# A change to a kernel

A Trainium2 kernel in raw Bass. Each change is traced through the code before it is run; then its result is given, and at the end why.

## The inputs

From the reference program:

~~~python
D_MODEL = 1024
BATCH = 1
SEQ = 256
DEPTH = 2
HEAD_DIM = 64
N_Q_HEADS = 8
N_KV_HEADS = 2
GQA_GROUP = N_Q_HEADS // N_KV_HEADS
ATTN_WIDTH = N_Q_HEADS * HEAD_DIM
KV_WIDTH = N_KV_HEADS * HEAD_DIM
QKV_COLS = ATTN_WIDTH + 2 * KV_WIDTH
CONV_WIDTH = D_MODEL - ATTN_WIDTH
IN_COLS = QKV_COLS + 3 * CONV_WIDTH
D_FF = 2752
BLOCK = 128
WINDOW = 128
N_BUCKETS = 32
MAX_DISTANCE = 128
GRID_W = 64
ROPE_THETA = 10000.0
SHORT_K = 3
HYENA_EMB = 33
HYENA_FILTER_WIDTH = 64
HYENA_MIN_DECAY = math.log(1e-2) / 0.3
HYENA_MAX_DECAY = math.log(1e-2) / 1.5
EPS = 1e-6
NEG_INF = -1e30
N_EVEN = (DEPTH + 1) // 2
N_ODD = DEPTH // 2
DEPTH_2 = 1
MEM_LEN = 256
LRU_WIDTH = 512
LRU_BLOCKS = 8
LRU_BLOCK = LRU_WIDTH // LRU_BLOCKS
CONV_WIDTH_2 = 4
LRU_C = 8.0
MLA_HEADS = 8
QK_NOPE = 64
QK_ROPE = 32
QK_HEAD = QK_NOPE + QK_ROPE
V_DIM = 64
Q_LORA = 256
KV_LORA = 128
MLA_WIDTH = MLA_HEADS * V_DIM
Q_BLOCK = 128
MIX_WIDTH = LRU_WIDTH + MLA_WIDTH
OFF_Y = LRU_WIDTH
MEM_HEADS = 4
def setup_inputs(seed=0):
    out = dict(first_inputs(seed))
    for name, value in second_inputs(seed + 1).items():
        if name != "x":
            out[name + "_2"] = value
    return out
def setup_inputs(seed=0):
    import zlib
    import numpy as np
    out = dict(_drawn_inputs(seed))
    spreads = {}
    factors = {'rel_table': 3.23,
     'norm_g': 3.282,
     'a_qk_g': 8.0,
     'a_sink': 8.0,
     'b_conv_b': 7.248,
     'c_qk_g': 8.0,
     'd_conv_b': 4.168,
     'd_f_b1': 4.389,
     'd_f_b2': 4.673,
     'd_f_b3': 3.906,
     'd_f_freq': 7.364,
     'lru_b_a_2': 64.0,
     'lru_b_i_2': 64.0,
     'q_a_norm_2': 2.679,
     'mla_q_norm_2': 3.827,
     'mla_k_norm_2': 2.885,
     'mem_attn_norm_2': 8.0,
     'mem_norm_2': 8.0,
     'mem_q_norm_2': 8.0,
     'mem_k_norm_2': 8.0,
     'ffn_conv_b_2': 64.0,
     'lru_conv_b_2': 3.65,
     'lru_out_norm_2': 4.334,
     'mla_out_norm_2': 4.944,
     'ffn_norm_2': 8.0}
    for name, (base, spread) in spreads.items():
        noise = np.random.default_rng([zlib.crc32(name.encode()), seed]).standard_normal(out[name].shape)
        drawn = base * np.exp(spread * noise) if base else spread * noise
        out[name] = __import__('jax').numpy.asarray(drawn.astype(out[name].dtype))
    for name, factor in factors.items():
        out[name] = (out[name] * factor).astype(out[name].dtype)
    return out
~~~

## The kernel

This version passes the check below. Parts that the changes do not touch are left out, as marked.

~~~python
import math
import numpy as np
import concourse.bass as bass
from concourse import mybir
ACT = mybir.ActivationFunctionType
ALU = mybir.AluOpType
AXX = mybir.AxisListType.X
F32 = mybir.dt.float32
F32R = mybir.dt.float32r
I32 = mybir.dt.int32
P = 128
S = 256
D = 1024
KD = D // P
HD = 64
NFF = 22
UNIT = 8 * P
ITEM = 3 * UNIT
MOD_ROWS = ITEM // D
# ... lines 20 to 26 stand in the diff
EPS = 1e-6
MAGIC = 1.5 * 2.0 ** 23
TWO_PI = (6.28125, 0.0019350051879882812, 2 * math.pi - 6.28125 - 0.0019350051879882812)
# ... lines 30 to 33 left out
    at, out = 0, {}
# ... lines 35 to 38 left out
PARAM, N_PARAM = columns([
    ("b_mod", 144), ("norm_g", 48), ("a_qg", 1), ("a_kg", 1), ("c_qg", 1), ("c_kg", 1),
    ("sink", 8), ("bconv_w", 12), ("bconv_b", 4), ("dconv_w", 36), ("dconv_b", 12), ("skip", 4),
    ("f_b", 3), ("f_freq", 1), ("attn_norm", 8), ("lconv_w", 32), ("lconv_b", 8), ("l_ba", 8),
# ... lines 43 to 57 stand in the diff
    ffns, rows = {}, {}
    for f, (a, b, late) in enumerate([(HEAD_MODS, 20, 1), (22, 34, 1), (34, 46, 0), (46, 48, 2)]):
        n = b - a
        ffns[f] = {(k * (NFF - 1)) // n: a + k for k in range(n)}
# ... lines 62 to 68 stand in the diff
            rows.setdefault(("win0", j - 2 + r), []).append((i, r))
# ... lines 70 to 79 stand in the diff
            units.extend((n, ("ffn", f, c), UNIT * k) for k, n in enumerate(names))
            if c in MODS_OF.get(f, {}):
                items.append((("mod", MODS_OF[f][c]), ITEM))
            if (f, c) == (3, 16):
                items.append((("lru", 0), 2048))
    def proj(name, n):
        for k in range(0, n, 3):
            items.append(((name, k // 3), min(3, n - k) * UNIT))
# ... lines 88 to 99 left out
    items.insert(len(items) - 2, (("mla", 0), 2 * 768 + 2 * 256 + 512 + 512))
# ... lines 101 to 103 left out
    memory_values(1, 3)
    proj("wmq", 4)
    proj("wmo", 4)
# ... lines 107 to 113 stand in the diff
UNIT_AT = {name: i for i, (name, _, _) in enumerate(UNITS)}
WIN0_ORDER = list(range(7)) + [k + c for c in range(4) for k in (11, 15, 7)]
WIN1_ORDER = list(range(7)) + [k + c for c in range(4) for k in (11, 15)] + list(range(7, 11))
# ... lines 117 to 120 left out
class Signals:
    def __init__(self, nc, known):
        self.nc, self.known, self.now, self.sems, self.found = nc, known, {}, {}, {}
    def sem(self, family):
        if family not in self.sems:
            self.sems[family] = self.nc.alloc_semaphore(family)
        return self.sems[family]
    def mark(self, family, *key, n=1):
        self.now[family] = self.now.get(family, 0) + n
        assert (family, key) not in self.found, (family, key)
        self.found[family, key] = self.now[family]
        return self.sem(family), n
    def at(self, family, *key):
        if self.known is not None:
            return self.sem(family), self.known[family, key]
        return self.sem(family), 1
def build(nc, stream, param_d, const_d, bias_d, filter_d, x_d, mem_d, pos_d, c_d, out_d, known):
    sig = Signals(nc, known)
    mark, at = sig.mark, sig.at
# ... lines 140 to 142 left out
    WH = sb("WH", PARTS * UNIT, F32R)
    WL = sb("WL", PARTS * UNIT, F32R)
    par, con = sb("par", N_PARAM), sb("con", N_CONST)
    def chunks(name, n, dt=F32):
        return sb(name, n * S, dt)[:, :].rearrange("p (c t) -> p c t", t=S)
    X = chunks("X", KD)
    XH, XL = chunks("XH", KD, F32R), chunks("XL", KD, F32R)
    MH, ML = chunks("MH", KD, F32R), chunks("ML", KD, F32R)
    SQ = chunks("SQ", KD)
    kf_mix = sb("kf_mix", 2 * 2 * 512 + KD * S)[:, :]
# ... lines 153 to 155 left out
    PR = sb("PR", NPROJ * PW)[:, :].rearrange("p (c t) -> p c t", t=PW)
    pr_flat = PR.rearrange("p c t -> p (c t)")
    scr = sb("scr", 2 * ITEM)
    knorm, cond = sb("knorm", 8), sb("cond", D)
    modv = sb("modv", 144)
    adav = sb("adav", 2 * 3 * 16)[:, :].rearrange("p (i k c) -> p i k c", k=2, c=8)
    SG, GH, GL = chunks("SG", 2), chunks("GH", 2, F32R), chunks("GL", 2, F32R)
    hstd = sb("hstd", S)
    att = sb("att", ITEM)
# ... lines 165 to 169 left out
    tmp = chunks("tmp", 2)
    G32 = tmp[:, 1, :]
    mrope = chunks("mrope", 2)
    rel_line_d = nc.dram_tensor("rel_line", [8, 512], F32)
    bank = [nc.alloc_psum_tensor(f"bank{b}", [P, 512], F32)[:, :] for b in range(8)]
    def halves(name):
# ... lines 176 to 181 stand in the diff
    line = kf_flat[0:8, N_BIAS:N_BIAS + 512]
    posi = kf_flat[:, N_BIAS + 512:N_BIAS + 512 + S].bitcast(I32)
    lat = kf_flat[:, 0:4 * S].rearrange("p (c t) -> p c t", t=S)
    def prm(name, i=0, n=1, rows=P):
        a = PARAM[name][0] + i
        return par[0:rows, a:a + n]
    def cst(name, i=0, n=None, rows=P):
        a, w = CONST[name]
        return con[0:rows, a + i:a + i + (w if n is None else n)]
    def bst(name, rows=P):
        a, w = BIAS[name]
        return kf_flat[0:rows, a:a + w]
    def fst(name, i=0, n=None, rows=P):
        a, w = FILTER[name]
        return scr[0:rows, a + i:a + i + (w if n is None else n)]
    ones = cst("ones")
    ident = cst("ident")
    def slot(name):
        i = PLACE[name] % RING
        return ring[:, i * ITEM:i * ITEM + COLS[name]]
    def landed(name):
        if name[0] == "lru":
# ... lines 204 to 210 stand in the diff
        if name[0] == "mla":
            return [("v_product", 1)]
        last = {}
        for u, (_, item, _) in enumerate(UNITS):
# ... lines 215 to 228 left out
    def raw(u):
        _, item, col = UNITS[u]
        return slot(item)[:, col:col + UNIT]
    def part(which, u, k, m=P):
        return which[:, (u % PARTS) * UNIT + k * m:(u % PARTS) * UNIT + (k + 1) * m]
    def part_all(which, u):
        return which[:, (u % PARTS) * UNIT:(u % PARTS + 1) * UNIT]
    def low_of(u):
        return f"low_{low_engine(u)}", u
# ... lines 238 to 244 stand in the diff
    MK = [PR[:, 10, body], PR[:, 11, body], SG[:, 0, :], SG[:, 1, :]]
    k_sq = [x.rearrange("p (c t) -> p c t", t=S) for x in (cond[:, 0:512], cond[:, 512:1024])] + [SG, tmp]
    def ada(l, i):
        return adav[:, 3 * l + i, 0, :], mod_cols(l, i, 0)
# ... lines 249 to 263 left out
    def norm_sq(k, c):
        N = NORMS[k]
        return N["sq"][c] if "sq" in N else SQ[:, 4 * N.get("second", 0) + c, :]
    def norm_rstd(k):
        N = NORMS[k]
        return N["rstd"] if "rstd" in N else tmp[:, N.get("second", 0), :]
    def norm_stat(k):
        N = NORMS[k]
        e = N.get("second", 0)
        return N["stat"] if "stat" in N else bank[4 if k == "lru" else 6][:, e * S:(e + 1) * S]
    def normed(k, c):
        return ("normed" if "out" in NORMS[k] else "norm_low"), k, c
# ... lines 276 to 284 left out
    HEADS = {
# ... lines 286 to 291 left out
        N = HEADS[k]
# ... lines 293 to 295 left out
    ROPES = {"c": (cst("cos"), cst("sin"), cst("swap"), P)}
# ... lines 297 to 377 left out
    def up_units(f, c):
        return UNIT_AT["w1", f, c], UNIT_AT["w3", f, c]
    def scaled(k, c):
# ... lines 381 to 388 left out
    with nc.Block() as block:
        @block.sync
        def _(sp):
# ... lines 392 to 403 stand in the diff
                    for l in range(2):
                        if i == MODS_OF[2 * l + 1][0]:
                            sp.wait_ge(*at("low_att", "ac"[l], 3))
                            sp.wait_ge(*at("low_conv", l, 3))
                    sp.dma_start(mod_slots[k], stream[ITEM_AT[name], :, 0:n]).then_inc(sig.sem(f"mod_landed{k}"), 16)
                elif name[0] == "lru":
                    sp.wait_ge(*at("mod_read", 2 * MOD_ITEMS - 1))
# ... lines 411 to 418 stand in the diff
                    sp.dma_start(slot(name), stream[ITEM_AT[name], :, 0:n])\
# ... lines 420 to 429 stand in the diff
                    sp.wait_ge(*at("line_ready"))
                    sp.dma_start(rel_line_d.ap(), line).then_inc(*mark("line_out", n=16))
                if name == ("win0", 2):
                    sp.wait_ge(*at("mod_read", 17))
                    sp.wait_ge(*at("line_out"))
                    skew = bass.AP(rel_line_d, 1, [[1, P], [512, 8], [1, 384]])
                    sp.dma_start(rel, skew).then_inc(*mark("rel_in", n=16))
                if name == ("ffn", 2, 1):
                    sp.wait_ge(*at("mod_read", MODS_OF[2][0] - 1))
                    sp.dma_start(scr[:, 0:N_FILTER], filter_d).then_inc(*mark("filter_in", n=16))
                if name == ("ffn", 3, 4):
                    sp.wait_ge(*at("low_conv", 1, 3))
                    sp.dma_start(memt, mem_d).then_inc(*mark("mem_in", n=16))
            for m in range(KD):
                sp.wait_ge(*at("x_added", "ffn4", m))
                sp.dma_start(out_d[:, m, :], X[:, m, :]).then_inc(*mark("out_stored", m, n=16))
            sp.wait_ge(*at("out_stored", KD - 1))
        @block.tensor
        def _(pe):
            reader = {}
            def take(b, *who):
                if b in reader:
                    pe.wait_ge(*at(*reader[b]))
                reader[b] = who
            def norm(k):
                take(6, "stat_root", k)
                norm_sum(k)
# ... lines 457 to 474 left out
            def ffn(f):
                key = ("sub", f // 2, 2 * (f % 2)) if f < 4 else "ffn2"
                follows = (("sub", 0, 1), ("sub", 1, 0), ("sub", 1, 1), "attn2", None)[f]
                def up(c):
# ... lines 479 to 482 left out
                    for a, u in enumerate(up_units(f, c)):
                        o = b[:, a * S:(a + 1) * S]
                        pe.wait_ge(*at("high", u))
                        for k in range(KD):
                            pe.matmul(o, part(WH, u, k), XH[:, k, :], start=(k == 0), stop=False)
                            pe.matmul(o, part(WH, u, k), XL[:, k, :], start=False, stop=False)
                        pe.wait_ge(*at(*low_of(u)))
                        for k in range(KD):
                            last = pe.matmul(o, part(WL, u, k), XH[:, k, :], start=False, stop=(k == KD - 1))
# ... lines 492 to 498 stand in the diff
                                if k == 0:
# ... lines 500 to 505 stand in the diff
                                pe.wait_ge(*at(*normed(key, k)))
# ... lines 507 to 512 stand in the diff
                    pe.wait_ge(*at("gated", f, c))
                    def out(m):
                        return bank[m // 2][:, (m % 2) * S:(m % 2 + 1) * S]
                    if c == NFF - 1 and f == 4:
                        pe.wait_ge(*at(*low_of(u)))
                        for m in range(KD):
                            for w, x in ((WH, GH), (WH, GL), (WL, GH)):
                                last = pe.matmul(out(m), part(w, u, m), x[:, c % 2, :], start=False, stop=(w is WL),
                                                 skip_group_check=True)
                            last.then_inc(*mark("ffn_out", f, m))
                        return
                    if c == NFF - 1:
# ... lines 525 to 527 left out
                        for m in range(KD):
                            before = pe.matmul(out(m), part(WL, p, m), GH[:, (c - 1) % 2, :], start=False, stop=False,
                                               skip_group_check=True)
                            if m == KD - 1:
                                before.then_inc(*mark("ffn_down", f, c - 1))
                            for w, x in ((WH, GH), (WH, GL), (WL, GH)):
                                last = pe.matmul(out(m), part(w, u, m), x[:, c % 2, :], start=False, stop=(w is WL),
                                                 skip_group_check=True)
# ... lines 536 to 540 left out
                    for m in range(KD):
                        if c == 0 and m % 2 == 0:
                            take(m // 2, "x_added", f"ffn{f}", m + 1)
                        pe.matmul(out(m), part(WH, u, m), GH[:, c % 2, :], start=(c == 0 and m % 2 == 0), stop=False,
                                  skip_group_check=True)
# ... lines 546 to 549 left out
                    for m in range(KD):
                        last = pe.matmul(out(m), part(WL, u, m), GH[:, c % 2, :], start=False, stop=False,
                                         skip_group_check=True)
# ... lines 553 to 594 left out
            def projection(name, high, low, order=None):
# ... lines 596 to 598 left out
                def passes(j, parts, ks=None, last_ks=True):
# ... lines 600 to 602 left out
                    for p in parts:
# ... lines 604 to 610 left out
                        for t in (range(2) if tokens else (0,)):
                            for k in (ks or range(kc)):
                                if j == 0 and p != "lh":
                                    pe.wait_ge(*at(*(high(k) if p == "hh" else low(k))))
                                first, wk = opens and k == (ks or [0])[0] and t == 0, part(w, u, blk + k)
                                lhs, rhs, o = (x[:, k, t * P:(t + 1) * P], wk, bank[b][:, t * P:(t + 1) * P]) if tokens \
                                    else (wk, x[:, k, :], bank[b][:, 0:S])
                                last = pe.matmul(o, lhs, rhs, start=first, stop=(p == parts[-1] and k == kc - 1),
                                                 skip_group_check=True)
# ... lines 620 to 666 left out
            def attention(a, waits, fill=lambda h, k: None, lead=lambda: None):
                A = ATT[a]
# ... lines 669 to 934 left out
        def _(act):
            rstd_read, hstd_read = [], []
            sq_read, cursor = [], [0, 0]
            def split_to(last):
                while cursor[0] <= min(last, len(UNITS) - 1):
                    u = cursor[0]
                    act.wait_ge(*landed(UNITS[u][1]))
                    if u >= PARTS:
                        act.wait_ge(*at(*unit_used(u - PARTS)))
                    act.activation(part_all(WH, u), raw(u), ACT.Copy).then_inc(*mark("high", u))
                    cursor[0] += 1
            def load_table(func):
                act.activation(small[:, 24:25], prm("eps"), func).then_inc(*mark("table", cursor[1]))
                act.wait_ge(*at("table", cursor[1]))
                cursor[1] += 1
            def squares(k, waits):
                begin_squares(k)
                for c in range(NORMS[k]["n"]):
                    square(k, c, waits)
# ... lines 954 to 962 left out
            def root(k):
                N = NORMS[k]
                act.wait_ge(*at("stat_sum", k))
                width = {2: 256, 1: 128, 4: 512, 8: 1024}[N["n"]]
                for w in rstd_read[-1:]:
                    if k != "mla":
                        act.wait_ge(*at(*w))
                rstd_read.append(scaled(k, N["n"] - 1))
                act.activation(norm_rstd(k), norm_stat(k), ACT.Sqrt, bias=prm("eps"), scale=1.0 / width)\
                    .then_inc(*mark("stat_root", k))
# ... lines 973 to 982 left out
            def norm(k, waits, ahead=-1):
                squares(k, waits)
                load_table(ACT.Sqrt)
                root(k)
                split_to(ahead)
                highs(k)
# ... lines 989 to 1073 left out
            def middle_tap(j):
                i = WIN1_ORDER[j] - 7
                act.wait_ge(*at("product", "win1", j))
                act.activation(short_dst(j), src_of("win1", j), ACT.Identity, bias=prm("dconv_b", i),
                               scale=prm("dconv_w", 12 + i)).then_inc(*mark("middle_tap", j))
            def win1_with_head(h):
                units = {0: 14, 1: 15, 2: 16, 4: 17, 6: 18}
# ... lines 1081 to 1142 left out
            def head_root(k):
# ... lines 1144 to 1149 left out
                act.activation(hstd[o:o + 16, :], bank[HEADS[k].get("stat", 6)][o:o + 16, 0:S], ACT.Sqrt, bias=par[o:o + 16, a:a + 1],
                               scale=1.0 / HEADS[k]["width"]).then_inc(*mark("head_root", k))
            def attention(a, between=lambda h: None):
                A = ATT[a]
                n = len(A["heads"])
                ahead = len(A.get("score_banks", (4, 5)))
                def exps(h):
# ... lines 1157 to 1159 left out
                    if h >= ahead:
                        act.wait_ge(*at("probs_turned", a, h - ahead))
                    if A["sink"]:
                        act.activation(stat_cols("sink", i), neg, ACT.Exp, bias=prm("sink", h)).then_inc(*mark("sink_exped", a, h))
                    for t in range(2):
                        src = sc[:, h % 2, t, :] if A["sink"] else bank[score_bank(a, h)][:, t * S:(t + 1) * S]
                        scale = 1.0 if A["sink"] else q_rate[a][:, h, t:t + 1] if a in q_rate else A["scale"]
# ... lines 1167 to 1185 left out
                    between(h)
                    if h > 0:
                        leave(h - 1)
# ... lines 1189 to 1198 stand in the diff
                norm(("sub", l, 1), added(f"ffn{2 * l}"), ahead=first_unit(f"win{l}") + 2)
                if l == 0:
                    win0_copies()
# ... lines 1202 to 1205 left out
                splits_and_norm(f"wout{l}", 8, ("sub", l, 2))
# ... lines 1207 to 1209 left out
            act.activation(norm_rstd("mem"), norm_stat("mem"), ACT.Sqrt, bias=prm("eps"), scale=1.0 / D).then_inc(*mark("stat_root", "mem"))
            def gates(d):
                for g in range(2):
                    for c in range(4):
                        act.wait_ge(*at("lru_product", d, g, c))
                        act.activation(LRU[d]["R" if g == 0 else "I"][:, c, :], bank[c][:, 0:S], ACT.Sigmoid,
                                       bias=prm("l_ba" if g == 0 else "l_bi", 4 * d + c)).then_inc(*mark("lru_gate", d, g, c))
            def rated(func, d, c, o, what):
                act.activation(o, LRU[d]["R"][:, c, :], func, scale=rates[:, 40 + 4 * d + c:41 + 4 * d + c]).then_inc(*mark(what, d, c))
            def evict(j):
# ... lines 1220 to 1222 left out
                if j < 2:
                    act.activation(lat[:, j, :], src, ACT.Square).then_inc(*mark("cq_squared", j))
                    act.activation(proj_dst("win2", j), src, ACT.Copy, scale=prm("qa_norm", j)).then_inc(*done)
# ... lines 1226 to 1239 left out
            def keys_and_values():
                for p in range(4):
                    act.wait_ge(*at("k_product", p))
                    act.activation(k_sq[p][0:64], pair(p, 64), ACT.Square).then_inc(*mark("k_squared", p))
                    act.activation(k96_pairs[p][0:64], pair(p, 64), ACT.Copy, scale=prm("mk_nope", rows=64)).then_inc(*mark("k_copied", p))
# ... lines 1245 to 1251 left out
            for j in range(12):
                if j == 4:
                    highs("mem")
                if j == 10:
                    act.wait_ge(*at("norm_low", "mem", KD - 1))
# ... lines 1257 to 1261 left out
                if j == 11:
                    head_root("mk")
                    act.wait_ge(*at("q_var"))
                    act.activation(rates[:, 0:16], rates[:, 0:16], ACT.Sqrt).then_inc(*mark("q_root"))
# ... lines 1266 to 1329 left out
            for j in range(4):
                act.wait_ge(*at("product", "wmq", j))
                act.activation(SQ[:, j, :], src_of("wmq", j), ACT.Square).then_inc(*mark("e_squared", j))
                act.activation(proj_dst("wmq", j), src_of("wmq", j), ACT.Copy, scale=prm("memq_norm")).then_inc(*mark("act_copied", "wmq", j))
# ... lines 1334 to 1336 left out
            act.activation(rates[:, 0:8], bank[6][:, 0:8], ACT.Sqrt, bias=prm("eps"), scale=1.0 / P).then_inc(*mark("e_root"))
# ... lines 1338 to 1342 left out
        def _(pool):
# ... lines 1344 to 1348 left out
            for u, (name, _, _) in enumerate(UNITS):
                if low_engine(u) == "pool":
                    pool.wait_ge(*at("high", u))
                    pool.tensor_tensor(part_all(WL, u), raw(u), part_all(WH, u).bitcast(F32), ALU.subtract)\
                        .then_inc(*mark("low_pool", u))
                if name == ("win2", 11):
# ... lines 1355 to 1361 left out
                    for d in range(2):
                        L = LRU[d]
                        pool.wait_ge(*at("lru_mult", d))
                        pool.tensor_tensor(L["X"], L["A"], L["I"], ALU.mult).then_inc(*mark("lru_add", d))
# ... lines 1366 to 1369 left out
                        step(pool.tensor_tensor(h, h, LRU[1]["I"][:, c, :], ALU.add))
                        pool.tensor_tensor(gel[:, c, :], gel[:, c, :], h, ALU.mult).then_inc(*mark("lru_out", c))
                if name == ("w2", 2, 12):
                    pool.wait_ge(*at("filter_squared"))
                    pool.tensor_tensor(sq_f[:, 0], sq_f[:, 0], sq_f[:, 1], ALU.add).then_inc(*mark("filter_both"))
                    pool.wait_ge(*at("filter_both"))
                    pool.tensor_tensor(sq_f[:, 0, 0], sq_f[:, 0, 0], sq_f[:, 0, 1], ALU.add).then_inc(*mark("filter_power"))
        @block.vector
        def _(dve):
            steps, cursor = [0], [0]
            def link(ins):
                steps[0] += 1
                ins.then_inc(*mark("dve_step", steps[0]))
                dve.wait_ge(*at("dve_step", steps[0]))
            def split_to(last):
                while cursor[0] <= min(last, len(UNITS) - 1):
                    u = cursor[0]
                    if low_engine(u) == "dve":
                        dve.wait_ge(*at("high", u))
                        dve.tensor_tensor(part_all(WL, u), raw(u), part_all(WH, u).bitcast(F32), ALU.subtract)\
                            .then_inc(*mark("low_dve", u))
                    cursor[0] += 1
# ... lines 1392 to 1397 left out
            def norm(k, between=None):
                norm_root(k)
                norm_parts_of(k, between)
            def norm_root(k):
                dve.wait_ge(*at("stat_root", k))
                link(dve.reciprocal(norm_rstd(k), norm_rstd(k)))
            def norm_parts_of(k, between=None):
                N = NORMS[k]
                n = N["n"]
                if k[0] == "sub":
                    dve.wait_ge(*at("ada_in", k[1], k[2]))
                norm_scale(k, range(n))
                if between:
                    between()
                if "out" not in N:
                    norm_lows(k)
            def norm_scale(k, chunks):
                N = NORMS[k]
                for c in chunks:
# ... lines 1417 to 1425 stand in the diff
                    if N["shift"] is None:
                        ins = dve.tensor_tensor(xl, sq, xh, ALU.subtract)
                    else:
                        ins = dve.scalar_tensor_tensor(xl, sq, N["shift"][:, c:c + 1], xh, ALU.add, ALU.subtract)
                    ins.then_inc(*mark("norm_low", k, c))
# ... lines 1431 to 1437 stand in the diff
                if r == MOD_ROWS - 1:
                    ins.then_inc(*mark("mod_read", i))
                    mod_done(i)
            def mod_done(i):
                if i in in_done:
                    l, k = in_done[i]
                    dve.wait_ge(*at("mod_read", i))
                    dve.scalar_tensor_tensor(adav[:, 3 * l + k, 0, :], mod_cols(l, k, 1), 1.0,
                                             prm("norm_g", (3 * l + k) * 8, 8), ALU.add, ALU.mult)\
                        .then_inc(*mark("ada_in", l, k))
                if i in gate_done:
                    l, k = gate_done[i]
                    dve.wait_ge(*at("mod_read", i))
# ... lines 1451 to 1532 left out
                    link(dve.tensor_scalar(ang, ang, prm("inv"), None, ALU.mult))
# ... lines 1534 to 1614 left out
            def rope(k, first=0, n=8):
                cos, sin, _, r = ROPES[k]
                order = ROPE_ORDER[k]
                for i, j in list(enumerate(order))[first:first + n]:
# ... lines 1619 to 1625 left out
                    dve.tensor_tensor(s, s, t, ALU.add).then_inc(*mark("rotated", k, j))
            def attention(a, between=lambda h: None, after=lambda h: None, lead=lambda: None):
                A = ATT[a]
                n = len(A["heads"])
                per = P // A["dv"]
                ahead = len(A.get("score_banks", (4, 5)))
                def maxima(h):
# ... lines 1633 to 1635 left out
                    if h >= ahead:
                        dve.wait_ge(*at("exped", a, h - ahead))
                    if A["sink"]:
                        for t in range(2):
                            ins = dve.scalar_tensor_tensor(sc[:, h % 2, t, :], b[:, t * S:(t + 1) * S], A["scale"],
                                                           rel[:, h, P * t:P * t + S][:, ::-1], ALU.mult, ALU.add)
# ... lines 1642 to 1650 left out
                            ins = dve.tensor_scalar(neg, mx, -A["scale"], None, ALU.mult)
# ... lines 1652 to 1673 left out
                for h in range(n):
# ... lines 1675 to 1677 left out
                    if h + ahead < n:
                        maxima(h + ahead)
                    if h + 1 < n:
                        probs(h + 1)
                    after(h)
                if per == 1:
                    low(n - 2)
# ... lines 1685 to 1700 stand in the diff
                name = f"win{l}"
                if l == 0:
                    u0 = first_unit(name)
# ... lines 1704 to 1736 left out
                else:
                    u0 = first_unit(name)
                    def short_conv(j):
# ... lines 1740 to 1742 left out
                        dve.scalar_tensor_tensor(o[:, 0:S - 1], src[:, 1:S], prm("dconv_w", 24 + i), o[:, 0:S - 1],
                                                 ALU.mult, ALU.add).then_inc(*mark("short_conv", j))
# ... lines 1745 to 1768 left out
                    def spectra_mult(h):
# ... lines 1770 to 1779 left out
                        dve.tensor_tensor(Y[:, 1, h, :], Y[:, 1, h, :], YT, ALU.add).then_inc(*mark("spectra_mult", h))
                    def gated(c):
                        dve.wait_ge(*at("skipped", c))
                        dve.wait_ge(*at("conv_sum", c))
                        dve.scalar_tensor_tensor(X1[:, c, :], bank[CONV_BANK[c]][:, 0:S], knorm[:, c:c + 1],
                                                 VH[:, c, :], ALU.mult, ALU.add).then_inc(*mark("convolved", c))
# ... lines 1786 to 1789 left out
                    def with_head(h):
                        units = {0: 14, 1: 15, 2: 16, 4: 17, 6: 18}
# ... lines 1792 to 1817 left out
            def lru_convs(c):
                dve.wait_ge(*at("act_copied", "win2", 4 + c))
                for k in range(1, 4):
                    for d in range(2):
                        o = LRU[d]["X"][:, c, :]
                        first, tap = (3 - k, 3 - k) if d == 0 else (PADL + k, k)
# ... lines 1824 to 1881 left out
                link(dve.tensor_tensor(L["I"], L["I"], L["X"], ALU.mult))
# ... lines 1883 to 1885 left out
                link(dve.tensor_tensor(L["X"], L["R"], L["R"], ALU.mult))
# ... lines 1887 to 1940 left out
def constants():
# ... lines 1942 to 1966 left out
    inv = np.float32(10000.0) ** (-np.arange(0, 32, 2, dtype=np.float32) / np.float32(32))
    pos = np.arange(S)
    ang = np.concatenate([(pos // 64).astype(np.float32)[:, None] * inv, (pos % 64).astype(np.float32)[:, None] * inv], 1)
    rows = (np.arange(P) % 64) // 2
# ... lines 1971 to 1987 left out
def feature_cols(a):
    return a.reshape(-1, P).T
# ... lines 1990 to 1993 left out
def lay_out(i):
    f = {k: np.asarray(v) for k, v in i.items()}
    par = np.zeros((P, N_PARAM), np.float32)
    put_p = lambda name, v, at=0: put(par, PARAM, name, v, at)
    put_p("b_mod", feature_cols(f["b_mod"]))
    put_p("norm_g", feature_cols(f["norm_g"]))
    for n, src in (("a", "a_qk_g"), ("c", "c_qk_g")):
        for k, what in enumerate(("qg", "kg")):
            put_p(f"{n}_{what}", np.tile(f[src][0, k], 2)[:, None])
    put_p("sink", np.tile(f["a_sink"][0], (P, 1)))
    for name, src in (("bconv_w", "b_conv_w"), ("bconv_b", "b_conv_b"), ("dconv_w", "d_conv_w"), ("dconv_b", "d_conv_b"),
# ... lines 2005 to 2010 left out
        put_p(name, feature_cols(f[src]))
    for k in range(3):
        put_p("f_b", f[f"d_f_b{k + 1}"].T, k)
    put_p("f_freq", f["d_f_freq"].T)
    put_p("mq_norm", f["mla_q_norm_2"].T)
    put_p("mk_norm", f["mla_k_norm_2"].T)
    for name, src in (("mq_swap", "mla_q_norm_2"), ("mk_swap", "mla_k_norm_2")):
# ... lines 2018 to 2023 stand in the diff
    put_p("inv", np.concatenate([np.zeros(64, np.float32), -inv, inv, -inv, inv])[:, None])
    con, bi, fi = constants()
    put(bi, BIAS, "rel_table", f["rel_table"])
    for k in range(4):
        put(fi, FILTER, f"w{k + 1}", f[f"d_f_w{k + 1}"][0])
    blocks = {}
    for l in range(2):
# ... lines 2031 to 2036 stand in the diff
        c = padded(w2, F, D).reshape(NFF, P, D)
        for j in range(NFF + 1):
            rows = [a[:, j].reshape(P, -1), b[:, j].reshape(P, -1)] if j < NFF else []
            blocks["ffn", n, j] = np.concatenate(rows + ([c[j - 1]] if j else []), 1)
    def proj(name, w, per=3):
        a = chunked(w)
        for k in range(0, a.shape[1], per):
            blocks[name, k // per] = a[:, k:k + per]
# ... lines 2045 to 2074 left out
    stream = np.zeros((len(ITEMS), P, ITEM), np.float32)
# ... lines 2076 to 2085 left out
    for _ in range(2):
# ... lines 2087 to 2094 left out
~~~

## The check

Each version is built for the chip and then run in the instruction-level simulator with its race detector on. The run must end, and the outputs must be finite and agree with the reference within bounds. A version can fail by a data race, a semaphore race, a deadlock, NaN or inf, wrong values, a read of memory that it has not written, or a refusal by the build. The simulator fills memory that was never written with NaN and refuses most reads of bytes that still belong to an earlier tile. The race detector takes semaphore waits and drains, with what follows from them, as order. Queue order serves between TensorE's matmuls and transposes, except in the row-tile case below; on another engine it does not order a compute instruction's write after an earlier compute instruction's read, whatever the distance. It also counts as data races, when nothing orders them, two engines on one PSUM bank and 32-partition quadrant, reads included; two matmuls from different row tiles of one tiling mode into one bank and quadrant; and two Pool instructions in which different Q7 cores both read or both write the same 16 partitions, the cores being counted from each operand's start partition. A wait on an engine's compute instruction covers its earlier compute instructions. Most reads of SBUF or PSUM bytes last written under another tensor's name are refused, padding included.

## Change 1, to the kernel above

~~~diff
--- before.py
+++ after.py
@@ -20,7 +20,7 @@
 MOD_ITEMS = 9 * D // (MOD_ROWS * P)
 RING = 3
 PARTS = 4
-HEAD_MODS = 6
+HEAD_MODS = 5
 PADL, PADR = 3, 3
 PW = S + PADL + PADR
 NPROJ = 19
@@ -43,15 +43,14 @@
     ("l_bi", 8), ("l_lam", 8), ("qa_norm", 2), ("kva_norm", 1), ("mq_norm", 1), ("mk_norm", 1), ("mq_swap", 1), ("mk_swap", 1), ("mk_nope", 1),
     ("lru_norm", 4), ("mla_norm", 4), ("mem_attn_norm", 8), ("mem_norm", 8), ("memq_norm", 1),
     ("memk_norm", 1), ("ffn_norm", 8), ("fconv_w", 3 * 2 * NFF), ("fconv_b", 2 * NFF),
-    ("eps", 1), ("inv", 1), ("halfpi", 1)])
+    ("eps", 1), ("inv", 1), ("halfpi", 1), ("c_col", 8)])
 CONST, N_CONST = columns([
     ("ones", P), ("ident", P), ("ind2", 8 * 16), ("ind1", 8 * 16), ("indt", 8 * P), ("swap", P), ("krswap", 32),
     ("cf", 2 * S), ("sf", 2 * S), ("ci", 2 * S), ("si", 2 * S), ("cos", S), ("sin", S)])
 BIAS, N_BIAS = columns([("rel_table", 8), ("onehot", 512), ("mask", 512)])
 FILTER, N_FILTER = columns([("z", S), ("w1", 64), ("w2", 64), ("w3", 64), ("w4", 1024), ("decay", 2 * 512)])
 def mod_plan():
-    slot = {i: i for i in range(HEAD_MODS)}
-    slot.update({i: i % 4 for i in range(HEAD_MODS, 20)})
+    slot = {i: i % 4 for i in range(HEAD_MODS, 20)}
     slot.update({20: 0, 21: 4})
     slot.update({i: i % 4 for i in range(22, 34)})
     slot.update({i: 2 + i % 2 for i in range(34, 48)})
@@ -62,7 +61,8 @@
         for c, i in ffns[f].items():
             for r in range(MOD_ROWS):
                 h = 2 * c + late + r
-                rows.setdefault((f, h // 2, h % 2), []).append((i, r))
+                if MOD_ROWS * i + r >= 2 * KD:
+                    rows.setdefault((f, h // 2, h % 2), []).append((i, r))
     win = {3: 20, 6: 21}
     for j, i in win.items():
         for r in range(MOD_ROWS):
@@ -70,10 +70,14 @@
     return slot, ffns, rows, win
 MOD_SLOT, MODS_OF, MOD_ROW_AT, WIN_MODS = mod_plan()
 def stream_plan():
-    items = [(("mod", i), ITEM) for i in range(HEAD_MODS)]
+    items = []
     units = []
     def ffn(f):
         for c in range(NFF + 1):
+            if (f, c) == (0, 0):
+                items.extend((("head", k), 2 * D) for k in range(3))
+            if (f, c) == (0, 1):
+                items.extend((("head", k), 2 * D) for k in range(3, KD))
             names = [("w1", f, c), ("w3", f, c)] if c < NFF else []
             names += [("w2", f, c - 1)] if c > 0 else []
             items.append((("ffn", f, c), UNIT * len(names)))
@@ -107,7 +111,7 @@
     ffn(4)
     return items, units
 ITEMS, UNITS = stream_plan()
-WEIGHTS = [name for name, _ in ITEMS if name[0] not in ("mod", "lru")]
+WEIGHTS = [name for name, _ in ITEMS if name[0] not in ("head", "mod", "lru")]
 PLACE = {name: i for i, name in enumerate(WEIGHTS)}
 COLS = dict(ITEMS)
 ITEM_AT = {name: i for i, (name, _) in enumerate(ITEMS)}
@@ -176,6 +180,10 @@
         return (MH, ML) if name in ("a", "wout0", "c", "wout1", "wmk") else (XH, XL)
     mod_slots = [scr[:, 0:ITEM], scr[:, ITEM:2 * ITEM], pr_flat[:, 0:ITEM], att[:, :], kf_mix[:, 0:ITEM],
                  ring[:, (RING - 1) * ITEM:RING * ITEM]]
+    head_slots = [scr[:, a:a + 2 * D] for a in (0, 2048, 4096)] + [pr_flat[:, a:a + 2 * D] for a in (0, 2048)] + \
+        [att[:, 0:2 * D], kf_mix[:, 0:2 * D], kf_mix[:, 2 * D:4 * D]]
+    head_before = {0: 1, 1: 2, 2: 4, 3: 5, 4: 7}
+    cond_col = knorm
     rel = scr[:, ITEM:2 * ITEM].rearrange("p (h m) -> p h m", m=384)
     sc = scr[:, 0:1024].rearrange("p (a q k) -> p a q k", a=2, q=2)
     MV = cond[:, :].rearrange("p (t n) -> p t n", t=2)
@@ -204,7 +212,7 @@
             return at("lru_landed")
         if name[0] == "mod":
             k = MOD_SLOT[name[1]]
-            return sig.sem(f"mod_landed{k}"), 16 * sum(MOD_SLOT[i] == k for i in range(name[1] + 1))
+            return sig.sem(f"mod_landed{k}"), 16 * sum(MOD_SLOT[i] == k for i in range(HEAD_MODS, name[1] + 1))
         i = PLACE[name]
         return sig.sem(f"slot_landed{i % RING}"), 16 * (i // RING + 1)
     def item_read(name):
@@ -238,7 +246,7 @@
     def mod_cols(l, i, k):
         a = l * 72 + (i * 3 + k) * 8
         return modv[:, a:a + 8]
-    in_done = {8 * (3 * l + i) + 5: (l, i) for l in range(2) for i in range(3)}
+    in_done = {8 * (3 * l + i) + 5: (l, i) for l in range(2) for i in range(3) if l + i > 0}
     gate_done = {8 * (3 * l + i) + 7: (l, i) for l in range(2) for i in range(3)}
     memt = scr[:, 4 * S:(4 + KD) * S].rearrange("p (c t) -> p c t", t=S)
     body = slice(PADL, PADL + S)
@@ -392,12 +400,19 @@
             sp.dma_start(par[:, :], param_d).then_inc(*mark("par_in", n=16))
             sp.dma_start(cond[:, :], c_d.partition_broadcast(P)).then_inc(*mark("c_in", n=16))
             sp.dma_start(con[:, 0:2 * P], const_d[:, 0:2 * P]).then_inc(*mark("ones_in", n=16))
+            sp.dma_start(X, x_d).then_inc(*mark("x_in", n=16))
             for name, n in ITEMS:
-                if name[0] == "mod":
+                if name[0] == "head":
+                    sp.dma_start(head_slots[name[1]], stream[ITEM_AT[name], :, 0:n]).then_inc(*mark(f"head_landed{name[1]}", n=16))
+                elif name[0] == "mod":
                     i = name[1]
                     k = MOD_SLOT[i]
-                    for p in [p for p in range(i) if MOD_SLOT[p] == k][-1:]:
-                        sp.wait_ge(*at("mod_read", p))
+                    before = [p for p in range(HEAD_MODS, i) if MOD_SLOT[p] == k]
+                    if before:
+                        sp.wait_ge(*at("mod_read", before[-1]))
+                    else:
+                        sp.wait_ge(*at("scale_row", head_before[k]))
+                        sp.wait_ge(*at("shift_sum", head_before[k]))
                     if i == WIN_MODS[6]:
                         sp.wait_ge(*at("line_out"))
                         sp.wait_ge(*at("pos_angle"))
@@ -411,8 +426,6 @@
                     sp.dma_start(att[:, 0:n], stream[ITEM_AT[name], :, 0:n]).then_inc(*mark("lru_landed", n=16))
                 else:
                     i = PLACE[name]
-                    if i == RING - 1:
-                        sp.wait_ge(*at("mod_read", HEAD_MODS - 1))
                     if i >= RING:
                         for w in item_read(WEIGHTS[i - RING]):
                             sp.wait_ge(*at(*w))
@@ -420,10 +433,9 @@
                         .then_inc(sig.sem(f"slot_landed{i % RING}"), 16)
                 if name == ("ffn", 0, 3):
                     sp.dma_start(con[:, 2 * P:N_CONST], const_d[:, 2 * P:N_CONST]).then_inc(*mark("con_in", n=16))
-                if name == ("mod", 1):
-                    sp.dma_start(X, x_d).then_inc(*mark("x_in", n=16))
                 if name == ("ffn", 0, 2):
-                    sp.wait_ge(*at("mod_read", 4))
+                    sp.wait_ge(*at("scale_row", 6))
+                    sp.wait_ge(*at("shift_sum", 6))
                     sp.dma_start(kf_flat[0:32, 0:N_BIAS], bias_d).then_inc(*mark("bias_in", n=16))
                     sp.dma_start(posi, pos_d.partition_broadcast(P)).then_inc(*mark("pos_in", n=16))
                 if name == ("ffn", 0, 14):
@@ -492,7 +504,19 @@
                         last.then_inc(*mark("w1_used" if a == 0 else "ffn_up", f, c))
                 def first_up(b):
                     units = list(enumerate(up_units(f, 0)))
+                    def lows(k):
+                        for a, u in units:
+                            pe.wait_ge(*at(*normed(key, k)))
+                            last = pe.matmul(b[:, a * S:(a + 1) * S], part(WH, u, k), XL[:, k, :], start=False,
+                                             stop=(k == KD - 1), skip_group_check=True)
+                            if k == KD - 1:
+                                last.then_inc(*mark("w1_used" if a == 0 else "ffn_up", f, 0))
+                    if f == 0:
+                        take(7, "shift", KD - 1)
                     for k in range(KD):
+                        if f == 0:
+                            for c in {0: range(4)}.get(k, range(k + 1, k + 2) if 3 <= k < 7 else ()):
+                                shift(c)
                         pe.wait_ge(*at("norm_high", key, k))
                         for a, u in units:
                             for which, w in ((WH, ("high", u)), (WL, low_of(u))):
@@ -500,6 +524,12 @@
                                     pe.wait_ge(*at(*w))
                                 pe.matmul(b[:, a * S:(a + 1) * S], part(which, u, k), XH[:, k, :],
                                           start=(which is WH and a == 0 and k == 0), stop=False, skip_group_check=True)
+                        if f == 0 and k >= 2:
+                            lows(k - 2)
+                    if f == 0:
+                        lows(KD - 2)
+                        lows(KD - 1)
+                        return
                     for a, u in units:
                         for k in range(KD):
                             if a == 0:
@@ -507,6 +537,15 @@
                             last = pe.matmul(b[:, a * S:(a + 1) * S], part(WH, u, k), XL[:, k, :], start=False,
                                              stop=(k == KD - 1), skip_group_check=True)
                         last.then_inc(*mark("w1_used" if a == 0 else "ffn_up", f, 0))
+                def shift(c):
+                    pe.wait_ge(*at(f"head_landed{c}"))
+                    if c == 0:
+                        pe.wait_ge(*at("cond_col"))
+                    w = head_slots[c][:, D:2 * D].rearrange("p (k m) -> p k m", k=KD)
+                    for k in range(KD):
+                        last = pe.matmul(bank[7][:, c:c + 1], w[:, k, :], cond_col[:, k:k + 1], start=(k == 0), stop=(k == KD - 1),
+                                         skip_group_check=True)
+                    last.then_inc(*mark("shift_sum", c))
                 def down(c):
                     u = UNIT_AT["w2", f, c]
                     pe.wait_ge(*at("high", u))
@@ -1189,10 +1228,29 @@
                 leave(n - 1)
             act.wait_ge(*at("par_in"))
             act.wait_ge(*at("c_in"))
+            act.activation(cond_col[:, :], prm("c_col", 0, KD), ACT.Silu).then_inc(*mark("cond_col"))
             act.activation(cond[:, :], cond[:, :], ACT.Silu).then_inc(*mark("cond"))
+            def shift(c):
+                act.wait_ge(*at("shift_sum", c))
+                act.activation(modv[:, c:c + 1], bank[7][:, c:c + 1], ACT.Identity, bias=prm("b_mod", c)).then_inc(*mark("shift", c))
+            def high(c):
+                act.wait_ge(*at("shift", c))
+                act.wait_ge(*at("scaled", ("sub", 0, 0), c))
+                act.activation(XH[:, c, :], norm_sq(("sub", 0, 0), c), ACT.Identity, bias=modv[:, c:c + 1])\
+                    .then_inc(*mark("norm_high", ("sub", 0, 0), c))
             for l in range(2):
                 if l == 0:
-                    norm(("sub", 0, 0), lambda c: [("x_in",)], ahead=up_units(0, 0)[1])
+                    squares(("sub", 0, 0), lambda c: [("x_in",)])
+                    load_table(ACT.Sqrt)
+                    root(("sub", 0, 0))
+                    for c in range(4):
+                        shift(c)
+                        if c == 2:
+                            split_to(up_units(0, 0)[1])
+                    for c in range(KD):
+                        if c >= 4:
+                            shift(c)
+                        high(c)
                 else:
                     norm(("sub", 1, 0), added("ffn1"), ahead=up_units(2, 0)[1] + 1)
                 ffn(2 * l)
@@ -1417,9 +1475,9 @@
                     o = N["out"][:, c, :] if "out" in N else norm_sq(k, c)
                     dve.scalar_tensor_tensor(o, N["src"][:, c, :], N["gain"][:, c:c + 1], norm_rstd(k),
                                              ALU.mult, ALU.mult).then_inc(*mark(*scaled(k, c)))
-            def norm_lows(k):
+            def norm_lows(k, chunks=None):
                 N = NORMS[k]
-                for c in range(N["n"]):
+                for c in chunks or range(N["n"]):
                     dve.wait_ge(*at("norm_high", k, c))
                     xh, xl = (x[:, N["at"] + c, :] for x in N.get("into", (XH, XL)))
                     sq, xh = norm_sq(k, c), xh.bitcast(F32)
@@ -1431,7 +1489,7 @@
             def mod_row(i, r):
                 w = mod_slots[MOD_SLOT[i]][:, r * D:(r + 1) * D]
                 col = MOD_ROWS * i + r
-                if r == 0:
+                if r == (1 if i == HEAD_MODS else 0):
                     dve.wait_ge(*landed(("mod", i)))
                 ins = dve.tensor_tensor_reduce(w, w, cond[:, :], 1.0, prm("b_mod", col), ALU.mult, ALU.add,
                                                accum_out=modv[:, col:col + 1])
@@ -1685,16 +1743,30 @@
                 low(n // per - 1)
             dve.wait_ge(*at("par_in"))
             dve.wait_ge(*at("cond"))
-            for i in range(HEAD_MODS):
-                for r in range(MOD_ROWS):
-                    mod_row(i, r)
-                if i == 2:
-                    norm_root(("sub", 0, 0))
+            first = ("sub", 0, 0)
+            def scale_row(c):
+                dve.wait_ge(*at(f"head_landed{c}"))
+                w = head_slots[c][:, 0:D]
+                dve.tensor_tensor_reduce(w, w, cond[:, :], 1.0, prm("b_mod", KD + c), ALU.mult, ALU.add,
+                                         accum_out=modv[:, KD + c:KD + c + 1]).then_inc(*mark("scale_row", c))
+            def head_scaled(c):
+                dve.wait_ge(*at("scale_row", c))
+                link(dve.scalar_tensor_tensor(adav[:, 0, 0, c:c + 1], modv[:, KD + c:KD + c + 1], 1.0, prm("norm_g", c),
+                                              ALU.add, ALU.mult))
+                norm_scale(first, range(c, c + 1))
+            for c in range(3):
+                scale_row(c)
+            norm_root(first)
+            for c in range(3):
+                head_scaled(c)
+            split_to(up_units(0, 0)[1])
+            for c in range(3, KD):
+                scale_row(c)
+                head_scaled(c)
+                norm_lows(first, range(c - 3, c - 2))
+            norm_lows(first, range(KD - 3, KD))
             for l in range(2):
-                if l == 0:
-                    split_to(up_units(0, 0)[1])
-                    norm_parts_of(("sub", 0, 0))
-                else:
+                if l == 1:
                     norm(("sub", 1, 0), lambda: split_to(up_units(2, 0)[1]))
                 ffn(2 * l)
                 norm(("sub", l, 1))
@@ -2018,6 +2090,7 @@
         g = f[src][0]
         put_p(name, np.concatenate([g[:64], np.roll(g[64:], 16), np.roll(g[64:], 16)])[:, None])
     put_p("mk_nope", np.concatenate([f["mla_k_norm_2"][0, :64], np.ones(32, np.float32)])[:, None])
+    put_p("c_col", feature_cols(f["c"]))
     put_p("eps", np.full((P, 1), EPS))
     put_p("halfpi", np.full((P, 1), math.pi / 2))
     inv = np.float32(10000.0) ** (-np.arange(0, 32, 2, dtype=np.float32) / np.float32(32))
@@ -2031,6 +2104,11 @@
         m = f["w_mod"][l].T.reshape(MOD_ITEMS, MOD_ROWS, P, D).transpose(0, 2, 1, 3)
         for k in range(MOD_ITEMS):
             blocks["mod", MOD_ITEMS * l + k] = m[k]
+    w = f["w_mod"][0]
+    shift = w[:, :D].reshape(KD, P, KD, P).transpose(2, 1, 0, 3)
+    scale = w[:, D:2 * D].T.reshape(KD, P, D)
+    for k in range(KD):
+        blocks["head", k] = np.concatenate([scale[k], shift[k].reshape(P, D)], 1)
     def ffn(n, w1, w3, w2):
         F = NFF * P
         a, b = chunked(padded(w1, D, F)), chunked(padded(w3, D, F))
~~~

### Trace

1. Hunks in order.
- `HEAD_MODS` 6 to 5.
- New parameter `c_col`, 8 columns.
- `mod_plan`: slots only from item 5 on; rows below 16 dropped.
- `stream_plan`: eight `head` items of 2048 columns; excluded from `WEIGHTS`.
- `head_slots` in `scr`, `pr_flat`, `att`, `kf_mix`; `head_before`; `cond_col = knorm`.
- `landed`: count starts at item 5. `in_done` loses (0, 0).
- Sync: `x_in` earlier, `head_landed{c}` DMAs, waits on `scale_row` and `shift_sum`; the ring wait on `mod_read` removed; the bias DMA waits on head 6.
- PE: `lows`, `take(7, "shift", 7)`, `shift(c)` into `bank[7][:, c:c+1]`.
- ACT: Silu into `cond_col`, `shift(c)` reading bank 7, `high(c)`.
- DVE: `norm_lows` chunks, `mod_row` landing wait, `scale_row`, `head_scaled`.
- Host: `c_col`, head blocks.

2. Mod rows. `MOD_ROWS` = 3072 // 1024 = 3. The first ffn now holds items 5 to 19, n = 15, so item 5 sits at c = 0. Its row 0 is column 15 and is dropped; rows 1 and 2 are columns 16 and 17. `if r == (1 if i == HEAD_MODS else 0)` moves the landing wait to row 1. Item 5 uses slot 1, and `landed` gives 16 × 1, matching the first DMA on `mod_landed1`. Counts agree.

3. Do mod DMAs overwrite head slots too early? Slot 0 is `scr[0:3072]`, overlapping heads 0 and 1; `head_before[0]` = 1. Slot 1 is `scr[3072:6144]`, overlapping heads 1 and 2; it waits on 2. Slot 2 overlaps heads 3 and 4 and waits on 4; slot 3 is `att` and waits on 5; slot 4 waits on 7. Each waits on both `scale_row` and `shift_sum`, and a wait on an engine's compute instruction covers its earlier compute instructions. The removed ring wait guarded `mod_slots[5]`, which no item uses now. The bias region was guarded by old slot 4, `kf_mix[0:3072]`; head 7 spans 2048 to 4096. The definition of `kf_flat` is left out, so its overlap with head 7 is not settled here.

4. Deadlock between sync and PE? Sync issues heads 0 to 2, `("ffn", 0, 0)`, then mod 5, which waits on `scale_row` 2 and `shift_sum` 2. Heads 3 to 7 come only afterwards. PE at k = 0 runs `shift(0..3)`: shifts 0 to 2 need only heads 0 to 2 and `cond_col`, so `shift_sum` 2 arrives before PE blocks on `head_landed3`. DVE's `scale_row(0..2)` needs `cond` and the first three heads. Sync proceeds and head 3 lands. DVE's `split_to` waits on `high`, which ACT emits after `shift(2)`; DVE `head_scaled(0..2)` precedes it. No cycle forms at this point.

5. Operands of PE `shift`. `w[:, k, :]` is [128, 128] fp32 and `cond_col[:, k:k+1]` is [128, 1] fp32, written by ACT under `knorm` and awaited through `cond_col` at c == 0. The output is one fp32 column in PSUM. Each group opens with `start=(k == 0)` and closes before the next begins, so clearing the bank's bits leaves earlier columns' data intact, as the Trainium skill's page "PSUM — Partial Sum Buffer" states: only bits are cleared. Host layout: `shift[k][p, kk, m]` = `w[kk·128+p, k·128+m]`, and `c_col[p, kk]` = `c[kk·128+p]`; the contraction is right. DVE writes only the first half of each head slot, PE reads only the second.

6. PE writes to bank 7, by hand. `{0: range(4)}.get(k, range(k+1, k+2) if 3 <= k < 7 else ())`:
- k = 0: `shift(0)`, `shift(1)`, `shift(2)`, `shift(3)` back to back.
- k = 1, 2: none.
- k = 3 to 6: `shift(4)` to `shift(7)`.
The only waits inside `shift(c)` are `pe.wait_ge(*at(f"head_landed{c}"))` and, for c == 0, `cond_col`. `take(7, "shift", KD - 1)` waits on any previous reader of bank 7 and registers `("shift", 7)` for the next taker; it puts nothing between the eight groups.

7. ACT reads of bank 7. `shift(c)` does `act.wait_ge(*at("shift_sum", c))`, then reads `bank[7][:, c:c + 1]` on all 128 partitions. The read of column 0 is ordered after PE group 0. Is it ordered against PE group 1, which writes column 1 of the same bank on all four quadrants? Of the waits inside `shift(c)`, group 1 follows only `head_landed0`, `cond_col` and `head_landed1`. `cond_col` is ACT's first marked instruction here, long before its `shift(0)`. Conversely ACT's `shift(0)` follows `squares`, `load_table` and `root`, whose `stat_sum` wait names PE's norm matmuls; those feed the `norm_high` that `first_up` needs, and nothing printed places them after group 1. The wait value for `shift_sum` 0 is 1, which covers group 0 only. Groups 1 and 2 are therefore unordered with ACT's read of column 0.

8. Could group 3 be ordered through sync? `head_landed3` follows sync's waits on `shift_sum` 2 and `scale_row` 2, signals from PE and DVE. Neither follows ACT's `shift(0..2)`: `scale_row(0..2)` waits only on `par_in`, `cond` and the heads. So group 3 is unordered with ACT's reads of columns 0, 1 and 2. The same skill page says a different address in one bank and quadrant still collides, and the check counts two engines on one bank and quadrant as a data race.

9. Later groups. Before `shift(4)` at k = 3, PE has waited on `norm_high` for k = 2. ACT's `high(2)` follows `shift(0..3)`, so group 4 is after those reads, and ACT's `shift(4)` waits on it. Before `shift(5)` at k = 4, PE has waited on `norm_high` 3 only; ACT's `shift(4)` comes after `high(3)`. The one other wait is `lows(1)`, on `norm_low` 1, which DVE emits after `norm_high` 1 and `head_scaled(4)`, none behind ACT's `shift(4)`. Group 5 is thus unordered with the read of column 4; groups 6 and 7 repeat the pattern against columns 5 and 6.

10. Remaining places. ACT `high(c)` waits on `shift` c before using `modv[:, c:c+1]` as bias, and DVE's `norm_lows` reads it behind `norm_high`. `head_scaled` waits on `scale_row` and links the `adav` write before `norm_scale`. `norm_lows` ranges give 0 to 4 in the loop, then 5 to 7: all eight. PE `lows(k - 2)` covers 0 to 5, then 6 and 7, with marks at k = 7. The `ada_in` wait for (0, 0) leaves with `norm_parts_of`. Whether ACT's `ffn` still splits from the right cursor lies in lines left out.

11. Weighing. Counts, slots, layout and wait cycles close. The bank 7 conflict of steps 7 to 9 is a missing order in the code and holds on every schedule, early in the first ffn. The bias overlap of step 3 is unsettled and would also be a race. Unseen lines could order the first groups only if PE's statistic sum came after them, which would leave groups 5 to 7 unordered still. The forecast is a data race: PE writing bank 7 against ACT reading it.

Verdict before the run: it fails with a data race (chance of passing: 7 in 100).

### Result

The version failed with a data race.

~~~text
PsumBankConflict: PSUM bank conflict (core 0): Activation READ(bank7) and the earlier PE WRITE(bank7) both use PSUM bank 7, partitions 0-31, and nothing orders them: the earlier instruction is PE instruction #24 and engine Activation is only synchronized with PE instructions through #16.
Prior Instruction I-530 :  PE Matmult out=[dt.float32@bank7_set+1:[[512, 128], [1, 1]]] in=[dt.float32@knorm_set+7:[[8, 128], [1, 1]], dt.float32@scr_set+3968:[[6144, 128], [1, 128]]] start_tensor_calc=False stop_tensor_calc=True tile_size=(128, 128) tile_position=(0, 0)  update:S[shift_sum]++1
Current Instruction I-13068 : ACT Activation wait:S[shift_sum]>=1 out=[dt.float32@modv_set:[[144, 128], [1, 1]]] in=[dt.float32@bank7_set:[[512, 128], [1, 1]], dt.float32@par_set:[[577, 128], [1, 1]], 1, 0] func=ActivationFunctionType.Identity  update:S[shift]++1
~~~

## Trying a fix

Step 7 found this fault, with steps 8 and 9 for later groups. Of the message, `bank7_set+1` and `scr_set+3968` are group 1's last matmul, PE #24; #16 closes group 0, which `shift_sum` >= 1 covers. Each group needs to wait for the preceding column's read.

~~~diff
--- before.py
+++ after.py
@@ -542,4 +542,6 @@
                     if c == 0:
                         pe.wait_ge(*at("cond_col"))
+                    else:
+                        pe.wait_ge(*at("shift", c - 1))
                     w = head_slots[c][:, D:2 * D].rearrange("p (k m) -> p k m", k=KD)
                     for k in range(KD):
~~~

Read c follows group c through `shift_sum`, and group c + 1 now follows read c, so all eight groups alternate with the reads. The new risk is a cycle: ACT's `shift(4)` to `shift(6)` stand behind `high(3)` to `high(5)`, but these need only scaled chunks and earlier shifts, never the blocked PE group. No count changes. The bias overlap and left-out lines could still hide a second fault. Chance of passing: 76 in 100.

The patched version passed the check.

The run confirms that ordering each group after the preceding read closes the reported race, and no second fault appeared; the patched version was not run on a chip. The patch cures the fault, but gives up groups 0 to 2 running back to back. For group 4 the new wait repeats an order that `norm_high` 2 already gave. No run tested alone the waits for groups 5 to 7.

## Why change 1 failed

Two engines must be kept apart per PSUM bank and quadrant, even at different columns. The rule comes from the message and from the Trainium skill's page "PSUM — Partial Sum Buffer". That page says the hardware raises a collision error and the reader can get wrong data, so a run on a chip can end with that error or read a wrong value when the two accesses overlap in time (not run).

Before the change, `mod_row` on DVE formed these columns straight into `modv`, with no PSUM bank between.

The trace in hindsight. Step 7 decided it and holds: the reported pair is the one it derived. Its ordering of the statistic sum rested on left-out lines; the message settles that for group 1.

Steps 3 and 10 also rested on left-out lines, for `kf_flat` and the split cursor. The patched version leaves both as they were and passes, so in the simulator neither doubt is a fault. The message does not report the races of steps 8 and 9, which rest on the printed code, and the patched version orders those pairs too.

To carry over. When a change packs several small matmul groups into columns of one PSUM bank while another engine reads finished columns, check each read against the later groups' writes as well as its own producer. Such a write and read need different banks, different quadrants, or an order between them. An existing wait may already give that order, as it did for group 4.
